# A change to a kernel

A Trainium2 kernel in raw Bass. Each change is traced through the code before it is run; then its result is given, and at the end why.

## The inputs

From the reference program:

~~~python
D_MODEL = 1024
BATCH = 1
SEQ = 128
DEPTH = 2
DEC_BATCH = 1
DEC_SEQ = 1024
PAST_LEN = 128
GRID_W = 64
N_RET_LAYERS = (DEPTH + 1) // 2
N_ATT_LAYERS = DEPTH // 2
HY_W = D_MODEL // 2
HY_EMB = 33
HY_BANDS = (HY_EMB - 1) // 2
HY_FF = 64
HY_TARGET = 1e-2
HY_FAST = 0.3
HY_SLOW = 1.5
RET_W = D_MODEL // 2
RET_HEADS = 4
RET_HEAD_DIM = RET_W // RET_HEADS
RET_CHUNK = 128
DIFF_HEADS = 8
DIFF_HEAD_DIM = D_MODEL // (2 * DIFF_HEADS)
Q_BLOCK = 128
ROPE_BASE = 10000.0
N_EXPERTS = 16
EC_FACTOR = 2
EXPERT_FF = 1024
EVEN_IN = 3 * HY_W + 4 * RET_W
EPS = 1e-6
kernel_name = "hyena_retnet_diffattn_ec_diffusion_step"
~~~

The reference program's inputs, by name, type and shape:

~~~text
x_prompt: float32 [1, 128, 1024]
x_sample: float32 [1, 1024, 1024]
state_ret: float32 [1, 1, 2, 4, 128, 128]
cache_k: float32 [1, 1, 128, 8, 128]
cache_v: float32 [1, 1, 128, 8, 128]
c: float32 [1, 1024]
c_ctx: float32 [1024]
w_mod: float32 [2, 1024, 6144]
b_mod: float32 [2, 6144]
norm1_g: float32 [2, 1024]
norm2_g: float32 [2, 1024]
w_in_even: float32 [1, 1024, 3584]
hy_short_w: float32 [1, 3, 1536]
hy_short_b: float32 [1, 1536]
hy_f1_w: float32 [1, 33, 64]
hy_f1_b: float32 [1, 64]
hy_freq1: float32 [1, 64]
hy_f2_w: float32 [1, 64, 64]
hy_f2_b: float32 [1, 64]
hy_freq2: float32 [1, 64]
hy_f3_w: float32 [1, 64, 2048]
hy_bias: float32 [1, 2, 512]
ret_decay: float32 [1, 2, 4]
w_out_even: float32 [1, 1024, 1024]
w_in_odd: float32 [1, 1024, 3072]
lam_q1: float32 [1, 64]
lam_k1: float32 [1, 64]
lam_q2: float32 [1, 64]
lam_k2: float32 [1, 64]
subln_g: float32 [1, 128]
w_out_odd: float32 [1, 1024, 1024]
moe_router: float32 [2, 1024, 16]
moe_wg: float32 [2, 16, 1024, 1024]
moe_wu: float32 [2, 16, 1024, 1024]
moe_wd: float32 [2, 16, 1024, 1024]
final_g: float32 [1024]
~~~

## The kernel

This version passes the check below. Parts that the changes do not touch are left out, as marked.

~~~python
from contextlib import ExitStack
import itertools
import math
import numpy as np
import concourse.bass as bass
from concourse import mybir
ALU = mybir.AluOpType
ACT = mybir.ActivationFunctionType
AX = mybir.AxisListType
F32 = mybir.dt.float32
I32 = mybir.dt.int32
U32 = mybir.dt.uint32
P = 128
D = 1024
DK = D // P
LAT, CTX = 1024, 128
NT = LAT + CTX
T = NT // P
# ... lines 19 to 21 left out
NE = 16
CAPL, CAPC = 2 * LAT // NE, 2 * CTX // NE
CAP = CAPL + CAPC
EPS = 1e-6
# ... lines 26 to 30 left out
def tables():
# ... lines 32 to 70 left out
    small = np.zeros((P, 16))
    small[:, 0] = P - 1 - i
    small[:, 1] = i
    small[:, 12] = i % 32 == 0
    small[:, 13] = i % 32 == 1
    small[:, 2:11] = i[:, None] + P * np.arange(T)[None, :]
    t["small"] = small
    t["ident"] = np.eye(P)
    t["pick"] = i[:, None] % 32 == np.arange(NE)[None, :]
# ... lines 80 to 89 left out
def build(nc, a, out, tab):
    with ExitStack() as ctx:
        def sb(name, shape, dt=F32):
            return ctx.enter_context(nc.sbuf_tensor(name, shape, dt))
        made = {}
# ... lines 95 to 111 stand in the diff
                   "a.kt": ("r.kt", T), "a.s": ("r.stmm", 16), "a.t": ("r.sc", T), "a.pv": ("h.x", 8),
                   "a.ckT": ("r.ktev", T), "a.tev": ("r.oev", T), "a.e": ("h.vtev", 24), "h.xt": ("f.h3", 36), "h.cx": ("f.abs", 36), "h.cs": ("f.acc", 18), "f.f3w": ("f.ones", 1),
                   "h.Y": ("f.taps", 36), "h.uw": ("f.dftmm", 18), "h.yc": ("f.sum", 2), "h.xh": ("f.fold", 2),
                   "h.cxev": ("p.u", 12), "h.ycev": ("f.arg", 2), "h.yev": ("f.sin", 2), "h.u0b": ("f.hb", 16),
                   "a.nm": ("r.sm", T), "a.a": ("r.qf", 8), "a.oev": ("r.on", T), "a.var": ("r.var", 1)}
        def common(name):
            head, _, tail = name.partition(".")
# ... lines 119 to 125 stand in the diff
                made[name] = ctx.enter_context(nc.semaphore(name))
            return made[name]
        ahead = {"e.dn": 1, "e.to": 1, "e.rows": 1, "e.hid": 1, "e.scattered": 1}
        def at(name, value):
            base, off, name = common(name)
            return s(base), value + off + ahead.get(name, 0)
        ring = sb("ring", [P, NS, U])
        hT = sb("hT", [P, DK * NT])
        yT = sb("yT", [P, DK * NT])
        big = sb("big", [P, 2 * T * D])
        misc = sb("misc", [P, 2048])
        ident = sb("ident_sb", [P, P])
        colA = sb("colA", [P, P])
        colB = sb("colB", [P, 80])
        modc = sb("modc", [P, 2, 48, 2])
        amul = sb("amul", [P, 2, 2, 8, 2])
        scond = sb("scond", [P, 8, 2])
        tmp16 = sb("tmp16", [P, 8, 2])
        small = sb("small_sb", [P, 16])
        stat = sb("stat", [P, 3, T])
        cdft = sb("cdft", [P, 4, P])
        fcol = sb("fcol", [64, 4])
        dk = sb("dk", [P, 5, 8])
        kdec = sb("kdec", [P, 2, 4])
# ... lines 150 to 155 stand in the diff
        ps = ctx.enter_context(nc.psum_tensor("ps", [P, 8, 512], F32))
        def bank(b, n=1):
            return ps[:, b:b + n, :].rearrange("p b n -> p (b n)")
        xd = nc.dram_tensor("x_res", [LAT, D], F32, kind="Internal").ap()
        xcd = nc.dram_tensor("x_res_ctx", [CTX, D], F32, kind="Internal").ap()
        xn_d = nc.dram_tensor("x_normed", [LAT, D], F32, kind="Internal").ap()
# ... lines 162 to 164 left out
        aftd = nc.dram_tensor("aff_t", [NE, LAT], F32, kind="Internal").ap()
# ... lines 166 to 174 left out
        for o in range(2):
            hy_units.append([unit(tab["fwd4"]),
                             unit(kd[o, 0], ("f.spec_out", 64 * 4 * (o + 1))), unit(kd[o, 1], None),
                             unit(tab["inv4"])])
# ... lines 179 to 197 left out
        hTv = hT[:, :].rearrange("p (k t) -> p k t", k=DK)
        yTv = yT[:, :].rearrange("p (k t) -> p k t", k=DK)
        X = big[:, 0:T * D].rearrange("p (t d) -> p t d", t=T)
        XN = big[:, T * D:2 * T * D].rearrange("p (t d) -> p t d", t=T)
# ... lines 202 to 272 left out
        oc = hT[:, 2048:4096].rearrange("p (d n) -> p d n", d=DK)
# ... lines 274 to 280 left out
        aff = yT[:, 0:144].rearrange("p (t e) -> p t e", t=T)
        affm = yT[:, 144:288].rearrange("p (t e) -> p t e", t=T)
        affT = yT[0:NE, 512:512 + NT]
# ... lines 284 to 290 left out
        iota = yT[:, 1920:2048]
        outT = yT[:, 3456:4480].rearrange("p (k c) -> p k c", k=8)
        onehot = yT[:, 4480:5504].rearrange("p (t n) -> p t n", t=8)
        ctxb = yT[:, 5504:7552].rearrange("p (e n) -> p e n", e=NE)
# ... lines 295 to 306 stand in the diff
            start_plan += [("sine", i, 0), ("mod", next(mods), 0)]
        for o in range(2):
            for j in range(2 * T):
                start_plan.append(("tap", o, j))
                if j % 3 == 2:
                    start_plan.append(("mod", next(mods), 0))
            start_plan.append(("sum", o, 0))
# ... lines 314 to 317 left out
        assert next(mods, None) is None
        even_jobs = ([(even_units[g], "N", t) for t in sum(at_first, ()) for g in range(2)]
                     + [(even_units[2], "T", c) for c in range(4)] + [(even_units[3], "T", c) for c in range(4)]
                     + [(even_units[4 + c // 4], "T", c % 4) for c in range(12)])
        odd_jobs = ([(odd_units[0], "N", t) for t in sum(by_three, ())]
# ... lines 323 to 350 left out
        def _(sp):
# ... lines 352 to 364 left out
            def experts(l):
                base = exp_units[l]
# ... lines 367 to 405 left out
        def _(pool):
            def ld(dst, src, name):
                pool.dma_start(dst, src).then_inc(s(name), 16)
# ... lines 409 to 461 left out
            def hyena():
# ... lines 463 to 483 left out
                for i in range(8):
                    if i < 7:
                        context(i + 1)
                    if 2 <= i < 6:
# ... lines 488 to 490 left out
                        ld(zT[1][:, i - 2, :], ud[8 + i - 2], "h.u2")
            hyena()
            def after_mixer(l):
                pool.wait_ge(*at(f"m{l}.big_free", 1))
                if l == 0:
                    load_x(a["x_sample"][0], a["x_prompt"][0])
# ... lines 497 to 502 stand in the diff
                            continue
                        pool.wait_ge(*at(f"o{l}.x", 2 * (t + 1)))
                        pool.dma_start(xd[t * P:(t + 1) * P, :], X[:, t, :]).then_inc(s(f"o{l}.x_out"), 16)
# ... lines 506 to 513 stand in the diff
                    for t in tiles:
                        if t == 8:
                            continue
                        pool.wait_ge(*at(f"n2{l}.xn", t + 1))
                        pool.dma_start(xn_d[t * P:(t + 1) * P, :], XN[:, t, :]).then_inc(s(f"o{l}.xn_out"), 16)
            def experts(l):
                m = f"e{l}."
                pool.wait_ge(*at(m + "affT", 2))
                pool.dma_start(aftd, affT[:, 0:LAT]).then_inc(s(m + "aft_out"), 16)
# ... lines 523 to 553 left out
            pool.wait_ge(*at("e0.xctx", 2))
            pool.dma_start(xcd, X[:, 8, :]).then_inc(s("x8.stored"), 16)
# ... lines 556 to 576 left out
            def norm_head(ch, h):
                pool.wait_ge(*at("a.var", h + 1))
# ... lines 579 to 600 left out
            for t in range(T):
                pool.wait_ge(*at("z.y", t + 1))
                dst = out[1][0, t * P:(t + 1) * P, :] if t < 8 else out[0][0]
                pool.dma_start(dst, XN[:, t, :]).then_inc(s("out"), 16)
# ... lines 605 to 607 left out
        def _(pe):
            pe.sem_inc(s("e.to"), ahead["e.to"])
            mm = nc.tensor.matmul
            tr = nc.tensor.transpose
            pe.wait_ge(*at("c.rows", 16 * 9))
            pe.wait_ge(*at("c.ident", 16))
            tr(ps[:, 0, 0:P], big[:, 0:P], ident[:, :]).then_inc(s("c.colT"), 1)
            tr(ps[:, 1, 0:73], big[0:73, P:2 * P], ident[0:73, 0:73]).then_inc(s("c.colT"), 1)
# ... lines 616 to 625 left out
            pe.wait_ge(*at("c.small", 32))
# ... lines 627 to 644 left out
            def sums(o):
# ... lines 646 to 648 left out
                i.then_inc(s("f.sum"), 1)
            for kind, o, j in start_plan:
# ... lines 651 to 667 left out
                elif kind == "dft":
# ... lines 669 to 680 left out
                    for half in range(2):
                        out_ = ps[:, b + half, :]
                        if j == 8:
                            i = mm(out_, cdft[:, half, :], FS[:, 8, half, :], start=True, stop=True)
                        elif j % 2 == 0:
                            for n in range(2):
                                i = mm(out_, fwd_even[f][:, 2 * half + n, kt * P:(kt + 1) * P],
                                       FS[:, 2 * half + n, f, :], start=n == 0, stop=n == 1)
                        else:
                            k = 2 * half + kt
                            for n in range(4):
                                i = mm(out_, fwd_odd[f][:, n, k * P:(k + 1) * P], FS[:, 4 + n, f, :],
# ... lines 693 to 711 stand in the diff
                if j >= 2:
                    pe.wait_ge(*at(p + "ev", j - 1))
                b = 3 * (j % 2)
                w = slot(n).rearrange("p (k n) -> p k n", k=DK)
                for k in range(DK):
                    if kind == "T":
                        for g in range(3):
                            i = mm(ps[:, b + g, 0:384], w[:, k, c * P:(c + 1) * P],
                                   hTv[:, k, g * 384:(g + 1) * 384], start=k == 0, stop=k == DK - 1)
                    else:
                        i = mm(ps[:, b, :], hTv[:, k, c * P:(c + 1) * P], w[:, k, :],
                               start=k == 0, stop=k == DK - 1)
                i.then_inc(s(p + "mm"), 1)
            def norm_project(p, groups, pj, jobs, per):
                tiles = sum(groups, ())
                for j, t in enumerate(tiles):
                    pe.wait_ge(*at(p + "xn", j + 1))
                    if j >= 2:
                        pe.wait_ge(*at(p + "evA", j - 1))
                        pe.wait_ge(*at(p + "evD", j - 1))
                    for c in range(DK):
                        i = tr(ps[:, 4 + 2 * (j % 2) + c // 4, (c % 4) * P:(c % 4 + 1) * P],
                               XN[:, t, c * P:(c + 1) * P], ident[:, :])
                        if c % 4 == 3:
                            i.then_inc(s(p + ("tA", "tD")[c // 4]), 1)
                    if j:
                        pe.wait_ge(*at(p + "evA", j))
                        pe.wait_ge(*at(p + "evD", j))
                        for g in range(per):
                            job(pj, jobs, per * (j - 1) + g)
                pe.wait_ge(*at(p + "evA", T))
                pe.wait_ge(*at(p + "evD", T))
# ... lines 744 to 765 left out
            def forward(i):
# ... lines 767 to 784 left out
                ins.then_inc(s("h.cx"), 1)
# ... lines 786 to 849 left out
            def hyena():
                def back(i):
# ... lines 852 to 856 left out
                    mm(ps[:, 6, 0:P], specc[:, i % 2, 1, :], cdft[:, 3, :], start=False, stop=True).then_inc(s("h.yc"), 1)
# ... lines 858 to 891 left out
            def gate_part(l, j, b=7):
                g, half = j // 2, j % 2
                if b == 7 and j:
                    pe.wait_ge(*at(f"o{l}.gev", j))
                for c in range(4):
                    i = mm(ps[:, b, c * P:(c + 1) * P], modc[:, l, 16 + 4 * half + c, g:g + 1].to_broadcast([P, P]),
                           ident[:, :], start=True, stop=True)
                i.then_inc(s(f"o{l}.g"), 1)
            def out_part(l, j, ks, first, last):
                n = (oute_units, outo_units)[l][j % 2]
                landed(pe, n)
                w = slot(n).rearrange("p (k n) -> p k n", k=DK)
                for k in ks:
                    i = mm(ps[:, j % 4, :], yTv[:, k, (j // 2) * P:(j // 2 + 1) * P], w[:, k, :],
# ... lines 906 to 911 stand in the diff
                    for j in range(4):
                        gate_part(l, j, 4 + j)
                for j in range(2 * T):
# ... lines 915 to 935 stand in the diff
                           pick.rearrange("p (o e) -> p o e", o=1).to_broadcast([P, 8, NE]), start=True, stop=True)
                i.then_inc(s(m + "lg"), 1)
                pe.wait_ge(*at(m + "aff", 1))
                for t in range(T):
                    i = tr(ps[0:NE, 1 + t // 4, (t % 4) * P:(t % 4 + 1) * P], aff[:, t, :], ident[:, :])
                    if t in (3, 7, 8):
                        i.then_inc(s(m + "at"), 1)
                def all_rows(e):
                    return ident[0:NE, e:e + 1].to_broadcast([NE, P])
                pe.wait_ge(*at(m + "affT", 2))
                for h in range(2):
                    i = mm(ps[:, 5 + h, :], all_rows(0), affT[:, 512 * h:512 * h + 512], start=True, stop=True)
                i.then_inc(s(m + "cast"), 1)
                pe.wait_ge(*at(m + "affT", 3))
                for e in range(NE):
                    i = mm(ps[:, e // 4, (e % 4) * P:(e % 4 + 1) * P], all_rows(e), affT[:, LAT:NT],
                           start=True, stop=True)
                    if e % 4 == 3:
                        i.then_inc(s(m + "cb"), 1)
# ... lines 955 to 963 left out
                def context_in(g, ks, bk):
                    e0, n = ctx_groups[g]
# ... lines 966 to 969 left out
                    i.then_inc(s(m + "cx"), 1)
# ... lines 971 to 984 left out
                for e in range(NE):
# ... lines 986 to 989 left out
                    for f in range(8):
# ... lines 991 to 1007 left out
                        if f == 7 and not more:
# ... lines 1009 to 1012 left out
                            i.then_inc(s(m + "c0"), 1)
# ... lines 1014 to 1057 left out
                for half in range(2):
                    pe.wait_ge(*at(m + "c1ev", half + 1))
                    hs = slice(512 * half, 512 * half + 512)
                    mm(ps[:, 3 + half, :], gcT[:, 0, :], octr[:, 0, hs], start=True, stop=False)
                    mm(ps[:, 3 + half, :], gcT[:, 1, :], octr[:, 1, hs], start=False, stop=True).then_inc(s(m + "cm"), 1)
                pe.wait_ge(*at(m + "rows", NE))
                pe.wait_ge(*at(m + "xctx", 2))
            def attention():
# ... lines 1066 to 1095 left out
                def turn(src, before, nt, first=True, ninth=True, oev=None):
# ... lines 1097 to 1104 left out
                    if ninth and nt == 9:
                        pe.wait_ge(*at("a.tev", before + 1))
                        tr(ps[:, 6, 0:P], src(8), ident[:, :]).then_inc(s("a.t"), 1)
# ... lines 1108 to 1141 left out
                pe.sem_inc(s(f"slot{swap_unit % NS}_free"), 1)
            pe.wait_ge(*at("f.spec", 18))
            pe.wait_ge(*at("mod.colev", len(mod_units)))
            norm_project("n10.", at_first, "p.", even_jobs, 2)
# ... lines 1146 to 1157 stand in the diff
            act.sem_inc(s("e.dn"), ahead["e.dn"])
            A = nc.scalar.activation
            def give_back(n):
                act.sem_inc(s(f"slot{n % NS}_free"), 1)
# ... lines 1162 to 1164 left out
            for kind, o, j in start_plan:
# ... lines 1166 to 1173 left out
                elif kind == "mod":
# ... lines 1175 to 1178 left out
                    A(mrow[o % 2], ps[:, 6, :], ACT.Copy).then_inc(s("mod.rowev"), 1)
            def norm(p, l, n, x_ready, groups=by_three, rows=None):
                def columns(js):
                    for j in js:
                        t = groups[j // 3][j % 3]
                        act.wait_ge(*at(p + "tA", j + 1))
                        g = int(t == 8)
                        for c in range(4):
                            i = A(hTv[:, c, t * P:(t + 1) * P], ps[:, 2 * (j % 4) if rows is None else 4 + 2 * (j % 2), c * P:(c + 1) * P],
                                  ACT.Identity, scale=amul[:, l, n, c, g:g + 1], bias=modc[:, l, 24 * n + c, g:g + 1])
                        i.then_inc(s(p + "evA"), 1)
                if rows is not None:
                    for k, tiles in enumerate(groups):
                        for t in tiles:
                            act.wait_ge(*x_ready(t))
                            A(XN[:, t, :], X[:, t, :], ACT.Square, accum_out=stat[:, 0, t:t + 1]).then_inc(s(p + "ssq"), 1)
                        act.wait_ge(*at(p + "var", k + 1))
                        A(stat[:, 2, tiles[0]:tiles[0] + 3], stat[:, 1, tiles[0]:tiles[0] + 3], ACT.Sqrt
                          ).then_inc(s(p + "std"), 1)
                        if k == 0:
                            columns(range(2))
                    for j in range(2, T):
                        rows(j - 2)
                        columns((j,))
                    rows(T - 2)
                    rows(T - 1)
                    return
                for k, tiles in enumerate(groups):
# ... lines 1207 to 1219 stand in the diff
                act.wait_ge(*at("r.d", 2))
                A(dk[:, 3, :], dk[:, 1, :], ACT.Ln).then_inc(s("r.da"), 1)
                act.wait_ge(*at("r.d", 3))
                A(cdec[:, :], dk[:, 0, :], ACT.Exp, scale=float(P)).then_inc(s("r.da"), 1)
# ... lines 1224 to 1227 left out
            def even_job(j):
# ... lines 1229 to 1234 left out
                if j < 18 and j % 2 == 0:
                    i = A(vtok[:, t, :], ps[:, b, :], ACT.Copy)
                elif j < 18:
                    i = A(gtok[:, t, :], ps[:, b, :], ACT.Silu)
                elif j < 26:
                    dst = (qT if j < 22 else kT)[:, t, :].rearrange("p (g t) -> p g t", g=3)
                    i = A(dst, three, ACT.Copy, scale=1.0 if j < 22 else float(P) ** -0.5)
# ... lines 1242 to 1267 left out
            def turned(i):
                for u, n in enumerate((512, 512, P)):
                    act.wait_ge(*at("h.vt", 3 * i + u + 1))
                    if u == 0 and i >= 6:
                        act.wait_ge(*at("h.x", i - 3))
                        act.wait_ge(*at("h.cx", i - 3))
                    A(vt[i][:, 512 * u:512 * u + n], ps[:, 6 + u % 2, 0:n], ACT.Copy).then_inc(s("h.vtev"), 1)
# ... lines 1275 to 1283 left out
            def context(i):
                act.wait_ge(*at("h.cx", i + 1))
                if i >= 2:
                    act.wait_ge(*at("h.cs", i - 1))
                A(xcev[:, i % 2], ps[:, 7, 0:2 * P].rearrange("p (f c) -> p f c", f=2), ACT.Copy).then_inc(s("h.cxev"), 1)
            def retention():
                for t in range(T):
                    act.wait_ge(*at("r.kt", t + 1))
                    A(ktok[:, t, :], ps[:, 6 + t % 2, :], ACT.Copy).then_inc(s("r.ktev"), 1)
                for c in range(T):
                    act.wait_ge(*at("r.o", c + 1))
                    act.wait_ge(*at("r.vd", min(9 + c + 1, 16)))
                    A(vtok[:, c, :], ps[:, 4 + c % 2, :], ACT.Copy).then_inc(s("r.oev"), 1)
                act.wait_ge(*at("r.var", 1))
                A(gstf[:, 108:144], gstf[:, 108:144], ACT.Sqrt).then_inc(s("r.std"), 1)
                turned(0)
                context(0)
                for t in range(T):
                    act.wait_ge(*at("r.ot", t + 1))
                    A(yTv[:, 4:8, t * P:(t + 1) * P], ps[:, 6 + t % 2, :].rearrange("p (h n) -> p h n", h=RH),
                      ACT.Copy).then_inc(s("r.otev"), 1)
            def hyena():
                def convolved(i):
# ... lines 1307 to 1309 left out
                    A(dst[:, LAT:NT], ps[:, 6, 0:P], ACT.Copy).then_inc(s("h.ycev"), 1)
                    act.wait_ge(*at("h.y", i + 1))
                    A(dst[:, 0:LAT].rearrange("p (m r) -> p r m", r=4),
                      ps[:, 4:6, :].rearrange("p b (r m) -> p (b r) m", r=2), ACT.Copy).then_inc(s("h.yev"), 1)
# ... lines 1314 to 1324 left out
            def gate_rows(l):
                for g in range(2):
                    for half in range(2):
                        act.wait_ge(*at(f"o{l}.g", 2 * g + half + 1))
                        A(grow[:, g, half * 512:(half + 1) * 512], ps[:, 4 + 2 * g + half if l else 7, :], ACT.Copy
                          ).then_inc(s(f"o{l}.gev"), 1)
# ... lines 1331 to 1339 stand in the diff
                    act.wait_ge(*at(m + "at", g + 1))
                    w = 512 if g < 2 else P
                    A(affT[:, 512 * g:512 * g + w], ps[0:NE, 1 + g, 0:w], ACT.Copy).then_inc(s(m + "affT"), 1)
                for g in range(4):
                    act.wait_ge(*at(m + "cb", g + 1))
                    A(ctxb[:, 4 * g:4 * g + 4, :], ps[:, g, :].rearrange("p (e n) -> p e n", e=4), ACT.Copy
                      ).then_inc(s(m + "cbev"), 1)
                def found_out(e):
                    act.wait_ge(*at(m + "fr", e + 1))
                    A(found_rows, ps[:, 7, 0:P], ACT.Copy).then_inc(s(m + "frev"), 1)
                def context_in(g, ks, bk, n_done):
                    e0, n = ctx_groups[g]
                    w = n * CAPC
                    act.wait_ge(*at(m + "cx", n_done + 1))
                    for j, k in enumerate(ks):
                        i = A(xc[:, e0:e0 + n, k, :], ps[:, bk, j * w:(j + 1) * w].rearrange("p (e c) -> p e c", e=n),
                              ACT.Identity, scale=amul[:, l, 1, k, 1:2], bias=modc[:, l, 24 + k, 1:2])
                    i.then_inc(s(m + "cxev"), 1)
                found_out(0)
                context_in(0, range(DK), 4, 0)
                for e in range(NE):
# ... lines 1361 to 1374 left out
                    if e == NE - 1:
                        act.wait_ge(*at(m + "c0", 1))
                        A(gcT, ps[:, 7, 0:2 * P].rearrange("p (g n) -> p g n", g=2), ACT.Copy).then_inc(s(m + "c0ev"), 1)
                        for h in range(2):
                            A(octr[:, 0, 512 * h:512 * h + 512], ps[:, h, :], ACT.Copy).then_inc(s(m + "c0ev"), 1)
                    act.wait_ge(*at(m + "to", e))
                    for d in range(8):
# ... lines 1382 to 1384 left out
                        A(outT[:, d, :], ps[:, 3 + d % 2, 0:CAPL], ACT.Copy,
                          scale=modc[:, l, 40 + d, 0:1])
                        A(oc[:, d, CAPC * e:CAPC * e + CAPC], ps[:, 3 + d % 2, CAPL:CAP], ACT.Copy,
                          scale=modc[:, l, 40 + d, 1:2]).then_inc(s(m + "dn"), 1)
                for h in range(2):
                    act.wait_ge(*at(m + "c1", h + 1))
                    A(octr[:, 1, 512 * h:512 * h + 512], ps[:, h, :], ACT.Copy).then_inc(s(m + "c1ev"), 1)
            def attention():
                act.wait_ge(*at("a.kt", 1))
                for g in range(2):
                    A(eb[:, 1, 0, g * 512:(g + 1) * 512], ps[:, 6 + g, :], ACT.Copy).then_inc(s("a.kctx"), 1)
# ... lines 1396 to 1400 left out
                def exps(n):
# ... lines 1402 to 1405 left out
                    for m in range(2):
                        act.wait_ge(*at("a.nm", 2 * n + m + 1))
                        c = (n % 4) * 8
                        A(eb[:, n % 2, m, 0:w], bank(3 * m, 3)[:, 0:w], ACT.Exp,
                          bias=gstf[:, c + 2 + m:c + 3 + m], accum_out=gstf[:, c + 4 + m:c + 5 + m]
                          ).then_inc(s("a.e"), 1)
                def evacuate(dst, before, nt, **kw):
                    for g in range((nt + 3) // 4):
                        w = min(512, nt * P - 512 * g)
                        act.wait_ge(*at("a.t", before + g + 1))
                        A(dst(512 * g, w), ps[:, 6 + g % 2, 0:w], ACT.Copy, **kw).then_inc(s("a.tev"), 1)
# ... lines 1417 to 1420 left out
                for n, (h, q) in enumerate(steps):
# ... lines 1422 to 1427 left out
                    if q == head_step and h:
                        evacuate(lambda o, w: yTv[:, h - 1, o:o + w], done, 9, scale=lamc[:, 6:7])
                        done = head_tev[h - 1]
                evacuate(lambda o, w: yTv[:, AH - 1, o:o + w], done, 9, scale=lamc[:, 6:7])
            act.wait_ge(*at("f.dftmm", 18))
            norm("n10.", 0, 0, lambda t: at(f"x{t}.landed", 16), at_first, even_rows)
            decays()
            for j in range(18, len(even_jobs)):
# ... lines 1436 to 1442 stand in the diff
            for j in range(T, len(odd_jobs)):
# ... lines 1444 to 1450 stand in the diff
        def _(dve):
            ts, tt, stt = nc.vector.tensor_scalar, nc.vector.tensor_tensor, nc.vector.scalar_tensor_tensor
            cp, rec, ms = nc.vector.tensor_copy, nc.vector.reciprocal, nc.vector.memset
            ch = Chain(dve, "dve.chain")
# ... lines 1455 to 1472 left out
            def sine_layer(i):
# ... lines 1474 to 1481 left out
                ts(harg, harg, 3.1415925, -3.1415925, ALU.min, ALU.max).then_inc(s("f.arg"), 1)
# ... lines 1483 to 1500 left out
            for kind, o, j in start_plan:
# ... lines 1502 to 1516 left out
                elif kind == "sum":
                    add_taps(o, 8)
                    first_taps(8)
                    dve.wait_ge(*at("f.sum", o + 1))
                    ch(ts(facc, ps[:, 4:6, :], EPS, None, ALU.add))
                    rec(facc, facc).then_inc(s("f.fold"), 1)
# ... lines 1523 to 1562 left out
            def rstd(p, k, tiles):
                sl = slice(tiles[0], tiles[0] + 3)
                dve.wait_ge(*at(p + "ssq", 3 * (k + 1)))
                ts(stat[:, 1, sl], stat[:, 0, sl], 1.0 / D, EPS, ALU.mult, ALU.add).then_inc(s(p + "var"), 1)
                dve.wait_ge(*at(p + "std", k + 1))
                ch(rec(stat[:, 1, sl], stat[:, 2, sl]))
            def normed(p, k, tiles):
                rstd(p, k, tiles)
                for t in tiles:
                    ts(XN[:, t, :], X[:, t, :], stat[:, 1, t:t + 1], None, ALU.mult).then_inc(s(p + "xn"), 1)
            def norm(p, l, n, groups=by_three, begin=0, early=False):
                def columns(js):
                    for j in js:
                        t = groups[j // 3][j % 3]
                        dve.wait_ge(*at(p + "tD", j + 1))
                        g = int(t == 8)
                        for c in range(4, 8):
                            i = ts(hTv[:, c, t * P:(t + 1) * P],
                                   ps[:, 5 + 2 * (j % 2) if early else 2 * (j % 4) + 1, (c - 4) * P:(c - 3) * P],
                                   amul[:, l, n, c, g:g + 1], modc[:, l, 24 * n + c, g:g + 1], ALU.mult, ALU.add)
                        i.then_inc(s(p + "evD"), 1)
                if early:
                    normed(p, 0, groups[0])
                    columns(range(2))
                    normed(p, 1, groups[1])
                    normed(p, 2, groups[2])
                    columns(range(2, T))
                    return
                for k in range(begin, 2):
                    normed(p, k, groups[k])
                columns(range(3))
                normed(p, 2, groups[2])
                columns(range(3, T))
            heads = lambda x: x.rearrange("p (h n) -> p h n", h=RH)
            def decays():
                dve.wait_ge(*at("r.tab", 16 * 6))
                dve.wait_ge(*at("c.small", 32))
# ... lines 1600 to 1605 left out
                ts(dk[:, 4, :], dk[:, 1, :], -1.0, None, ALU.add).then_inc(s("r.d"), 1)
# ... lines 1607 to 1614 left out
                for d in range(2):
                    ts(kdec[:, d, :], dk[:, 0, 4 * d:4 * d + 4], small[:, d:d + 1], None, ALU.mult)
                    for h in range(RH):
                        lg = dk[:, 0, 4 * d + h:4 * d + h + 1]
# ... lines 1619 to 1644 left out
            def retention():
# ... lines 1646 to 1708 left out
                ts(gstf[:, 108:144], gmv[:, :, 1], EPS, None, ALU.add).then_inc(s("r.var"), 1)
                dve.wait_ge(*at("r.std", 1))
# ... lines 1711 to 1718 left out
            def hyena():
# ... lines 1720 to 1757 left out
                def sums(i):
                    y2, g = yb[i % 2].rearrange("p (g e f c) -> p g e f c", g=2, e=2, f=2), spec[i % 3]
                    dve.wait_ge(*at("h.cx", min(i + 2, 8)))
# ... lines 1761 to 1772 left out
                for i in range(8):
                    item(i)
                    sums(i)
                    if i >= 2:
# ... lines 1777 to 1782 stand in the diff
                for t in range(T):
                    g = int(t == 8)
                    dve.wait_ge(*at(f"x{t}.landed", 16 * (2 + 2 * l if t < 8 else 2 + l)))
                    for half in range(2):
                        hs = slice(512 * half, 512 * half + 512)
# ... lines 1788 to 1799 stand in the diff
                wide = lambda x: x.rearrange("p (t o) -> p t o", o=1).to_broadcast([P, T, NE])
                ch(nc.vector.tensor_reduce(rowmax[:, 0, :], lg, AX.X, ALU.max))
                tt(affm, lg, wide(rowmax[:, 0, :]), ALU.subtract).then_inc(s(m + "sub"), 1)
                dve.wait_ge(*at(m + "exp", 1))
                ch(nc.vector.tensor_reduce(rowmax[:, 1, :], affm, AX.X, ALU.add))
                ch(rec(rowmax[:, 1, :], rowmax[:, 1, :]))
                tt(aff, affm, wide(rowmax[:, 1, :]), ALU.mult).then_inc(s(m + "aff"), 1)
                dve.wait_ge(*at(m + "aff", 1))
                for b in range(2):
                    cp(tg[:, b, :, 0], small[:, 2:10])
                ch(ms(cnt, 0.0))
                def column(b, e):
                    ch(cp(tg[:, b, :, 1:2], aff[:, 0:8, e:e + 1]))
                def rank_tile(row, b, t):
                    mine = tg[:, b, t, 1:2]
                    t0 = P * t
                    if t0:
                        ch.raised(ts(junk[:, 0:t0], row[:, 0:t0], mine, 0.0, ALU.is_ge, ALU.add,
                                     accum_out=cnt[:, t, 0:1]))
                    ch.raised(ts(junk[:, t0:LAT], row[:, t0:LAT], mine, 0.0, ALU.is_gt, ALU.add,
                                 accum_out=cnt[:, t, 1:2]))
                    ch(stt(eqjunk, row[:, t0:t0 + P], mine, lower, ALU.is_equal, ALU.mult,
                           accum_out=cnt[:, t, 2:3]))
                def finish_rank(n):
                    nc.vector.tensor_reduce(rank, cnt, AX.X, ALU.add).then_inc(s(m + "ranked"), 1)
# ... lines 1825 to 1833 left out
                def context_ranks(g):
                    e0, n = ctx_groups[g]
# ... lines 1836 to 1851 left out
                def columns_in(e):
# ... lines 1853 to 1856 left out
                    for bk in range(2):
                        dve.wait_ge(*at(m + "ti", 2 * e + bk + 1))
# ... lines 1859 to 1862 left out
                dve.wait_ge(*at(m + "cast", 1))
# ... lines 1864 to 1874 left out
                for e in range(NE):
# ... lines 1876 to 1899 left out
                    ts(orow[e % 2], bank(5, 2), gate[:, e % 2, 0:1], None, ALU.mult).then_inc(s(m + "rows"), 1)
                for half in range(2):
                    hs = slice(512 * half, 512 * half + 512)
                    dve.wait_ge(*at(m + "cm", half + 1))
                    tt(X[:, 8, hs], X[:, 8, hs], ps[:, 3 + half, :], ALU.add).then_inc(s(m + "xctx"), 1)
# ... lines 1905 to 1917 left out
            def attention():
# ... lines 1919 to 1926 left out
                def mix(n):
# ... lines 1928 to 1933 left out
                    e0, e1 = eb[:, n % 2, 0, 0:w], eb[:, n % 2, 1, 0:w]
                    stt(e0, e1, gstf[:, c + 7:c + 8], e0, ALU.mult, ALU.add).then_inc(s("a.a"), 1)
# ... lines 1936 to 1938 left out
                for n, (h, q) in enumerate(steps):
# ... lines 1940 to 1948 left out
                    ts(o[:, q, :], ps[:, 7, 0:P], gstf[:, r:r + 1], None, ALU.mult).then_inc(s("a.oev"), 1)
                    dve.wait_ge(*at("a.oev", n + 1))
                    ch(stt(junk2, o[:, q, :], 1.0, o[:, q, :], ALU.mult, ALU.mult, accum_out=gstf[:, 36 + q:37 + q]))
                    if q == 8:
                        if h:
                            dve.wait_ge(*at("a.on", h))
                        ch(ts(gstf[:, 48:57], gstf[:, 36:45], 1.0 / P, EPS, ALU.mult, ALU.add))
                        ts(gstf[:, 60:69].bitcast(I32), gstf[:, 48:57].bitcast(I32), 1, None, ALU.arith_shift_right
                           ).then_inc(s("a.var"), 1)
                        dve.wait_ge(*at("a.var", h + 1))
                dve.wait_ge(*at("a.on", AH))
                dve.sem_inc(s("m1.big_free"), 1)
            norm("n10.", 0, 0, at_first, early=True)
            decays()
            short_conv()
            retention()
            hyena()
# ... lines 1966 to 1978 stand in the diff
                rstd("z.", k, tiles)
                for t in tiles:
                    stt(XN[:, t, :], X[:, t, :], stat[:, 1, t:t + 1], misc[:, 0:1024], ALU.mult, ALU.mult
                        ).then_inc(s("z.y"), 1)
_OUTS = [(1, CTX, D), (1, LAT, D), (1, 1, 2, RH, P, P), (1, 1, CTX, AH, P), (1, 1, CTX, AH, P)]
def kernel(**inputs):
# ... lines 1985 to 1987 left out
    arrays, a, tab = {}, {}, {}
# ... lines 1989 to 1991 left out
    for name, v in tables().items():
        arrays["tab_" + name] = v
        tab[name] = nc.dram_tensor("tab_" + name, v.shape, F32, kind="ExternalInput").ap()
    out = [nc.dram_tensor(f"out_{i}", shape, F32, kind="ExternalOutput").ap() for i, shape in enumerate(_OUTS)]
    build(nc, a, out, tab)
    r = run_bass_kernel_spmd(nc, [arrays], core_ids=[0])
    return tuple(r.results[0][f"out_{i}"] for i in range(len(_OUTS)))
~~~

## The check

Each version is built for the chip and then run in the instruction-level simulator with its race detector on. The run must end, and the outputs must be finite and agree with the reference within bounds. A version can fail by a data race, a semaphore race, a deadlock, NaN or inf, wrong values, a read of memory that it has not written, or a refusal by the build. The simulator fills memory that was never written with NaN and refuses most reads of bytes that still belong to an earlier tile.

## Change 1, to the kernel above

~~~diff
--- before.py
+++ after.py
@@ -95,17 +95,17 @@
         shared = {"n10.": ("n.", 0), "n20.": ("n.", 1), "n11.": ("n.", 2), "n21.": ("n.", 3), "z.": ("n.", 4),
                   "o0.": ("o.", 0), "o1.": ("o.", 1), "e0.": ("e.", 0), "e1.": ("e.", 1),
                   "m0.": ("m.", 0), "m1.": ("m.", 1)}
-        adds = {"n.ssq": T, "n.var": 3, "n.std": 3, "n.xn": T, "n.tA": T, "n.tD": T, "n.evA": T, "n.evD": T,
+        adds = {"n.ssq": T, "n.var": (0, 3, 7, 10, 14), "n.std": (0, 3, 7, 10, 14), "n.xn": T, "n.tA": T, "n.tD": T, "n.evA": T, "n.evD": T,
                 "n.y": 0, "n.g": 0,
                 "o.g": 4, "o.gev": 4, "o.mm": 2 * T, "o.x": 2 * T, "o.x_out": 16 * 8, "o.xn_out": 16 * 8,
                 "m.big_free": 1,
-                "e.tab": 64, "e.lg": 4, "e.lpart": 3, "e.sub": 1, "e.exp": 1, "e.aff": 1, "e.at": 3, "e.affT": 3,
+                "e.tab": 48, "c.small": 16, "e.lg": 4, "e.lpart": 3, "e.sub": 1, "e.exp": 1, "e.aff": 1, "e.at": 3, "e.affT": 3,
                 "e.aft_out": 16, "e.bc0": 7 * 16, "e.bc1": 8 * 16, "e.oh": NE, "e.ranked": NE, "e.ix": NE,
                 "e.pe_ctx": 15, "e.act_ctx": 14, "e.dve_ctx": 4,
                 "e.fr": NE, "e.frev": NE, "e.idx": NE, "e.xs0": 8 * 16, "e.xs1": 8 * 16, "e.ti": 2 * NE, "e.te": 2 * NE,
                 "e.gu": 8 * NE, "e.sg": 8 * NE, "e.hid": 8 * NE, "e.d": 8 * NE, "e.dn": 8 * NE,
                 "e.to": NE, "e.rows": NE, "e.added": 16 * NE, "e.scattered": NE}
-        carried = {"e.cast": ("e.pe_ctx", 0), "e.cb": ("e.pe_ctx", 1), "e.cx": ("e.pe_ctx", 5), "e.c0": ("e.pe_ctx", 10),
+        carried = {"e.rw": ("c.small", 32), "e.cast": ("e.pe_ctx", 0), "e.cb": ("e.pe_ctx", 1), "e.cx": ("e.pe_ctx", 5), "e.c0": ("e.pe_ctx", 10),
                    "e.c1": ("e.pe_ctx", 11), "e.cm": ("e.pe_ctx", 13),
                    "e.cbev": ("e.act_ctx", 0), "e.cxev": ("e.act_ctx", 4), "e.c0ev": ("e.act_ctx", 9),
                    "e.c1ev": ("e.act_ctx", 12), "e.coh": ("e.dve_ctx", 0), "e.xctx": ("e.dve_ctx", 2),
@@ -119,7 +119,8 @@
             pre, k = shared.get(head + ".", (head + ".", 0))
             name = pre + tail if _ else name
             base, off = carried.get(name, (name, 0))
-            return base, off + (k * adds[base] if k else 0), name
+            each = adds[base] if k else 0
+            return base, off + (each[k] if isinstance(each, tuple) else k * each), name
         def s(name):
             name = common(name)[0]
             if name not in made:
@@ -150,6 +151,7 @@
         cdec = sb("cdec", [P, 8])
         gst = sb("gst", [P, 3, T * 8])
         lamc = sb("lamc", [P, 8])
+        rw = cdft[:, 0, :]
         gstf = gst[:, :, :].rearrange("p a t -> p (a t)")
         ones = gstf[:, 0:P]
         gmv = gstf[:, 0:72].rearrange("p (j c) -> p j c", c=2)
@@ -295,12 +297,14 @@
         junk = yT[:, 7552:8576]
         eqjunk = yT[:, 8576:8704]
         found_rows = yT[:, 8704:8832]
-        rw = yT[:, 2048:2176]
         pick = yT[:, 2176:2192]
         lpart = yT[:, 2304:2304 + NT]
         ctx_groups = ((0, 4), (4, 12))
         by_three = ((0, 1, 2), (3, 4, 5), (6, 7, 8))
         at_first = ((6, 7, 8), (0, 1, 2), (3, 4, 5))
+        second_norm_groups = ((0, 1, 2), (3, 4, 5), (6, 7), (8,))
+        turn_behind = {8: 0, 9: 1, 10: 2, 14: 3, 15: 4, 16: 5}
+        turn_bank = (4, 4, 4, 4, 4, 4, 2, 4, 0)
         mods = iter(range(len(mod_units)))
         start_plan = []
         for i in range(2):
@@ -497,6 +501,10 @@
                 else:
                     pool.wait_ge(*at("x8.stored", 16))
                     load_x(xd, xcd)
+                if l:
+                    pool.wait_ge(*at("e0.lg", 4))
+                ld(rw.rearrange("p (k e) -> p k e", k=DK),
+                   a["moe_router"][l].rearrange("(k p) e -> p k e", p=P), f"e{l}.rw")
                 for tiles in by_three:
                     for t in tiles:
                         if t == 8:
@@ -506,8 +514,6 @@
                     if tiles[0] == 6:
                         pool.wait_ge(*at(f"o{l}.mm", 18))
                         m = f"e{l}."
-                        ld(rw.rearrange("p (k e) -> p k e", k=DK),
-                           a["moe_router"][l].rearrange("(k p) e -> p k e", p=P), m + "tab")
                         ld(pick, tab["pick"], m + "tab")
                         ld(lower, tab["lower"], m + "tab")
                         ld(iota, tab["iota"], m + "tab")
@@ -693,19 +699,26 @@
                                        start=n == 0, stop=n == 3)
                     i.then_inc(s("f.dftmm"), 1)
             mod_cols(len(mod_units) - 1)
-            def norm(p, groups=by_three):
-                for j, t in enumerate(sum(groups, ())):
-                    pe.wait_ge(*at(p + "xn", j + 1))
-                    if j >= 4:
-                        pe.wait_ge(*at(p + "evA", j - 3))
-                        pe.wait_ge(*at(p + "evD", j - 3))
-                    for c in range(DK):
-                        i = tr(ps[:, 2 * (j % 4) + c // 4, (c % 4) * P:(c % 4 + 1) * P],
-                               XN[:, t, c * P:(c + 1) * P], ident[:, :])
-                        if c % 4 == 3:
-                            i.then_inc(s(p + ("tA", "tD")[c // 4]), 1)
-                pe.wait_ge(*at(p + "evA", T))
-                pe.wait_ge(*at(p + "evD", T))
+            def turn_tile(p, j):
+                pe.wait_ge(*at(p + "xn", j + 1))
+                if j:
+                    pe.wait_ge(*at(p + "evA", j if j < 6 else 6))
+                    pe.wait_ge(*at(p + "evD", j if j < 6 else 6))
+                for c in range(DK):
+                    i = tr(ps[:, turn_bank[j] + c // 4, (c % 4) * P:(c % 4 + 1) * P],
+                           XN[:, j, c * P:(c + 1) * P], ident[:, :])
+                    if c % 4 == 3:
+                        i.then_inc(s(p + ("tA", "tD")[c // 4]), 1)
+            def logits(l, j, bk):
+                p, m = f"n2{l}.", f"e{l}."
+                pe.wait_ge(*at(m + "rw", 16))
+                pe.wait_ge(*at(p + "evA", 3 * j + 3))
+                pe.wait_ge(*at(p + "evD", 3 * j + 3))
+                for k in range(DK):
+                    g, wide = k % 4, 32 if k < 4 else NE
+                    i = mm(ps[32 * g:32 * g + wide, bk, 0:384], rw[:, NE * k:NE * k + wide],
+                           hTv[:, k, 384 * j:384 * (j + 1)], start=k < 4, stop=k >= 4, tile_position=(0, 32 * g))
+                i.then_inc(s(m + "lg"), 1)
             def job(p, jobs, j):
                 n, kind, c = jobs[j]
                 landed(pe, n)
@@ -906,6 +919,13 @@
                            start=first and k == ks[0], stop=last and k == ks[-1])
                 if last:
                     i.then_inc(s(f"o{l}.mm"), 1)
+            def second_norm_behind(l, j):
+                if j == 8:
+                    pe.wait_ge(*at(f"o{l}.gev", 4))
+                if j in turn_behind:
+                    turn_tile(f"n2{l}.", turn_behind[j])
+                if j == 11:
+                    logits(l, 0, 6)
             def out_project(l, us):
                 p = f"o{l}."
                 if l:
@@ -915,21 +935,22 @@
                     if j >= 4:
                         pe.wait_ge(*at(p + "x", j - 3))
                     out_part(l, j, range(4) if l == 0 and j < 4 else range(DK), l == 1 or j >= 4, True)
+                    second_norm_behind(l, j)
+                pe.wait_ge(*at(p + "x", 2 * T - 2))
+                turn_tile(f"n2{l}.", 6)
+                turn_tile(f"n2{l}.", 7)
+                logits(l, 1, 7)
                 pe.wait_ge(*at(p + "mm", 2 * T))
                 for n in us:
                     pe.sem_inc(s(f"slot{n % NS}_free"), 1)
                 pe.wait_ge(*at(p + "x", 2 * T))
-                pe.wait_ge(*at(p + "gev", 4))
+                turn_tile(f"n2{l}.", 8)
+                pe.wait_ge(*at(f"e{l}.lpart", 1))
+                logits(l, 2, 6)
             def experts(l):
                 m = f"e{l}."
                 base = exp_units[l]
-                pe.wait_ge(*at(m + "tab", 64))
-                for j in range(3):
-                    for k in range(DK):
-                        g, wide = k % 4, 32 if k < 4 else NE
-                        i = mm(ps[32 * g:32 * g + wide, j, 0:384], rw[:, NE * k:NE * k + wide],
-                               hTv[:, k, 384 * j:384 * (j + 1)], start=k < 4, stop=k >= 4, tile_position=(0, 32 * g))
-                    i.then_inc(s(m + "lg"), 1)
+                pe.wait_ge(*at(m + "tab", 48))
                 pe.wait_ge(*at(m + "lpart", 3))
                 for t in range(T):
                     i = mm(ps[:, 3 + t // 4, (t % 4) * P:(t % 4 + 1) * P], lpart[:, t * P:(t + 1) * P],
@@ -1146,12 +1167,10 @@
             retention()
             hyena()
             out_project(0, oute_units)
-            norm("n20.")
             experts(0)
             norm_project("n11.", by_three, "q.", odd_jobs, 1)
             attention()
             out_project(1, outo_units)
-            norm("n21.")
             experts(1)
         @block.scalar
         def _(act):
@@ -1207,13 +1226,54 @@
                     for t in tiles:
                         act.wait_ge(*x_ready(t))
                         A(XN[:, t, :], X[:, t, :], ACT.Square, accum_out=stat[:, 0, t:t + 1]).then_inc(s(p + "ssq"), 1)
-                    if k == 2 and l is not None:
-                        columns(range(3))
                     act.wait_ge(*at(p + "var", k + 1))
                     A(stat[:, 2, tiles[0]:tiles[0] + 3], stat[:, 1, tiles[0]:tiles[0] + 3], ACT.Sqrt
                       ).then_inc(s(p + "std"), 1)
-                if l is not None:
-                    columns(range(3, T))
+            def second_norm(l):
+                p, m = f"n2{l}.", f"e{l}."
+                def square(t):
+                    act.wait_ge(*at(f"o{l}.x", 2 * t + 2))
+                    A(XN[:, t, :], X[:, t, :], ACT.Square, accum_out=stat[:, 0, t:t + 1]).then_inc(s(p + "ssq"), 1)
+                def root(k):
+                    sl = slice(second_norm_groups[k][0], second_norm_groups[k][-1] + 1)
+                    act.wait_ge(*at(p + "var", k + 1))
+                    A(stat[:, 2, sl], stat[:, 1, sl], ACT.Sqrt).then_inc(s(p + "std"), 1)
+                def columns(t):
+                    act.wait_ge(*at(p + "tA", t + 1))
+                    g = int(t == 8)
+                    for c in range(4):
+                        i = A(hTv[:, c, t * P:(t + 1) * P], ps[:, turn_bank[t], c * P:(c + 1) * P],
+                              ACT.Identity, scale=amul[:, l, 1, c, g:g + 1], bias=modc[:, l, 24 + c, g:g + 1])
+                    i.then_inc(s(p + "evA"), 1)
+                def parts(j):
+                    act.wait_ge(*at(f"o{l}.mm", 2 * T))
+                    act.wait_ge(*at(m + "lg", j + 1))
+                    A(lpart[:, 384 * j:384 * (j + 1)], ps[:, (6, 7, 6)[j], 0:384], ACT.Copy).then_inc(s(m + "lpart"), 1)
+                square(0)
+                square(1)
+                square(2)
+                root(0)
+                square(3)
+                columns(0)
+                square(4)
+                columns(1)
+                columns(2)
+                square(5)
+                root(1)
+                square(6)
+                columns(3)
+                square(7)
+                columns(4)
+                root(2)
+                columns(5)
+                columns(6)
+                square(8)
+                columns(7)
+                root(3)
+                parts(0)
+                parts(1)
+                columns(8)
+                parts(2)
             def decays():
                 act.wait_ge(*at("r.d", 1))
                 A(dk[:, 2, :], dk[:, 1, :], ACT.Exp, scale=-1.0).then_inc(s("r.da"), 1)
@@ -1331,9 +1391,6 @@
             def experts(l):
                 m = f"e{l}."
                 base = exp_units[l]
-                for j in range(3):
-                    act.wait_ge(*at(m + "lg", j + 1))
-                    A(lpart[:, 384 * j:384 * (j + 1)], ps[:, j, 0:384], ACT.Copy).then_inc(s(m + "lpart"), 1)
                 act.wait_ge(*at(m + "sub", 1))
                 A(affm, affm, ACT.Exp).then_inc(s(m + "exp"), 1)
                 for g in range(3):
@@ -1436,7 +1493,7 @@
                 even_job(j)
             retention()
             hyena()
-            norm("n20.", 0, 1, lambda t: at("o0.x", 2 * t + 2))
+            second_norm(0)
             experts(0)
             norm("n11.", 1, 0, lambda t: at(f"x{t}.landed", 48) if t < 8 else at("e0.xctx", 2),
                  rows=odd_job)
@@ -1444,7 +1501,7 @@
                 odd_job(j)
             attention()
             gate_rows(1)
-            norm("n21.", 1, 1, lambda t: at("o1.x", 2 * t + 2))
+            second_norm(1)
             experts(1)
             norm("z.", None, 0, lambda t: at(f"x{t}.landed", 80) if t < 8 else at("e1.xctx", 2))
         @block.vector
@@ -1777,6 +1834,23 @@
                         gated(i - 2)
                 gated(6)
                 gated(7)
+            def second_normed(l, k):
+                p, tiles = f"n2{l}.", second_norm_groups[k]
+                sl = slice(tiles[0], tiles[-1] + 1)
+                dve.wait_ge(*at(p + "ssq", tiles[-1] + 1))
+                ts(stat[:, 1, sl], stat[:, 0, sl], 1.0 / D, EPS, ALU.mult, ALU.add).then_inc(s(p + "var"), 1)
+                dve.wait_ge(*at(p + "std", k + 1))
+                ch(rec(stat[:, 1, sl], stat[:, 2, sl]))
+                for t in tiles:
+                    ts(XN[:, t, :], X[:, t, :], stat[:, 1, t:t + 1], None, ALU.mult).then_inc(s(p + "xn"), 1)
+            def second_columns(l, t):
+                p = f"n2{l}."
+                dve.wait_ge(*at(p + "tD", t + 1))
+                g = int(t == 8)
+                for c in range(4, 8):
+                    i = ts(hTv[:, c, t * P:(t + 1) * P], ps[:, turn_bank[t] + 1, (c - 4) * P:(c - 3) * P],
+                           amul[:, l, 1, c, g:g + 1], modc[:, l, 24 + c, g:g + 1], ALU.mult, ALU.add)
+                i.then_inc(s(p + "evD"), 1)
             def out_project(l):
                 p = f"o{l}."
                 dve.wait_ge(*at(p + "gev", 4))
@@ -1788,12 +1862,22 @@
                         dve.wait_ge(*at(p + "mm", 2 * t + half + 1))
                         ch(tt(XN[:, t, hs], ps[:, (2 * t + half) % 4, :], grow[:, g, hs], ALU.mult))
                         tt(X[:, t, hs], X[:, t, hs], XN[:, t, hs], ALU.add).then_inc(s(p + "x"), 1)
-                    if t in (3, 6):
-                        normed(f"n2{l}.", t // 3 - 1, by_three[t // 3 - 1])
+                        j = 2 * t + half
+                        if j in (7, 13):
+                            second_normed(l, j // 7 - 1)
+                        if j == 16:
+                            second_normed(l, 2)
+                        if j in turn_behind:
+                            second_columns(l, turn_behind[j])
+                second_columns(l, 6)
+                second_normed(l, 3)
+                second_columns(l, 7)
+                second_columns(l, 8)
             def experts(l):
                 m = f"e{l}."
-                dve.wait_ge(*at(m + "tab", 64))
+                dve.wait_ge(*at(m + "tab", 48))
                 dve.wait_ge(*at(f"n2{l}.evD", T))
+                dve.wait_ge(*at(m + "lpart", 2))
                 ms(ps[:, 7, 0:P], 0.0)
                 dve.wait_ge(*at(m + "lg", 4))
                 lg = bank(3, 3).rearrange("p (t e) -> p t e", e=P)[:, 0:T, 0:NE]
@@ -1966,13 +2050,11 @@
             dve.wait_ge(*at("h.z", 8))
             dve.sem_inc(s("m0.big_free"), 1)
             out_project(0)
-            norm("n20.", 0, 1, begin=2)
             experts(0)
             norm("n11.", 1, 0, early=True)
             rope()
             attention()
             out_project(1)
-            norm("n21.", 1, 1, begin=2)
             experts(1)
             dve.wait_ge(*at("z.g", 16))
             for k, tiles in enumerate(by_three):
~~~

### Trace

1. Hunks in order.
 - `adds`: `n.var`/`n.std` become tuples (0,3,7,10,14); `e.tab` 64→48; `c.small` 16 is new. `carried` gains `e.rw` on `c.small`, offset 32.
 - `common()` indexes tuples.
 - `rw` moves from yT[2048:2176] to `cdft[:, 0, :]`; three tables of groups, turns and banks are added.
 - Pool: the router load moves to just after `load_x`, with an `e0.lg` wait for l=1.
 - PE: `norm` is replaced by `turn_tile` (banks 4/5, 2/3, 0/1) and `logits` (banks 6, 7, 6), interleaved in `out_project`; `experts` loses its logits loop.
 - ACT: `second_norm` replaces `norm("n2x")`, and `parts` replaces the lpart copies.
 - DVE: `second_normed` and `second_columns` run inside `out_project`; `experts` waits `tab` 48 and `lpart` 2.

2. Counts. `n.var` per phase: n10 3, n20 4, n11 3, n21 4, z 3. The prefixes are 0,3,7,10,14, which is the tuple. For k=0, `each` is 0, so the tuple branch is not taken and the offset is 0. `second_norm_groups` has four groups, with tiles 3+3+2+1=9, so `ssq` and `xn` stay at T. `e.tab` now has pick, lower and iota = 48; layer 1 waits 96. The counts close.

3. `e.rw`. `at("e0.rw",16)` is c.small ≥ 48 and `at("e1.rw",16)` is ≥ 64. Can the new +16 satisfy an old wait of 32 early? The start-up waits on PE and in DVE `decays` precede `dve.sem_inc(s("m0.big_free"), 1)` causally, and Pool issues the load only after `pool.wait_ge(*at(f"m{l}.big_free", 1))`. The second load follows `e0.lg` 4, which PE raises after its ≥48 waits. Each router load is the only DMA in flight on `c.small` at its time, so for these loads the Trainium skill's DMA warning about two sharing one semaphore is not met.

4. `rw` bytes. Is `cdft[:, 0, :]` still read by the Hyena context transforms when the load lands? DVE `sums` waits `h.cx` up to 8, the increments on PE's forward transforms, and DVE then reaches `h.z` 8 and `big_free`. The back transform printed reads `cdft[:, 3, :]`, outside the overwritten row. In layer 1, `e0.lg` 4 comes after all three layer-0 logits groups. The TensorE page says matmuls complete in program order, so those reads are over. The widest slice is `rw[:, 48:80]`, the last `rw[:, 112:128]`; both are inside 128 columns. Other users of cdft in left-out lines cannot be seen.

5. First trips, l=0. PE j=0..7 put outputs in banks j%4, waiting `x` j-3 from j=4. DVE at j=7 enters `second_normed(l,0)`: it waits ssq 3. ACT squares 0..2 need x 2, 4, 6, all raised. `root(0)` takes var 1 and gives std 1; DVE raises xn 1..3. PE j=8 issues its product, waits gev 4, then turns tile 0 into banks 4,5. DVE j=8 waits mm 9, issued before the turn, then `second_columns(0)` waits tD 1. ACT `square(3)` needs x 8, which is there, then `columns(0)`.

6. Does ACT `square(4)` before `columns(1)` close a cycle? It needs x 10, DVE's j=9, which needs mm 10. PE issues that before `turn_tile(1)`, and DVE raises x before `second_columns(1)`. `turn_tile(1)` needs evA 1 and evD 1, both earlier. No cycle.

7. Middle trips. j=10 turns tile 2 (evA 2). j=11 issues output 11, then `logits(l,0,6)` waits evA/evD 3; ACT's `columns(2)` comes before `square(5)`, whose x 12 needs only mm 12. After j=13 DVE waits ssq 6 (`square(5)`), var 2 and std 2. j=14 turns tile 3. ACT `square(6)` needs x 14, `columns(3)`, then `square(7)` needs x 16, from mm 16 issued before `turn_tile(4)`. These close.

8. Last trips. DVE at j=16 waits ssq 8: squares 6 and 7 come before ACT `columns(4)`. ACT's `root(2)` follows `columns(4)`, whose tA 5 needs xn 5 and evA/evD 4, all raised. Then xn 7, 8 and `second_columns(5)`. PE issues output 17, waits x 16, turns 6, turns 7. DVE after `second_columns(6)` waits ssq 9. ACT does `columns(6)`, `square(8)` (x 18), `columns(7)` (tA 8, from a turn needing only evA/evD 6), `root(3)`. So DVE gets std 4 and raises xn 9. PE raises lg 1, 2 without evD 8. `turn_tile(8)` then runs; ACT `parts(0)`, `parts(1)`, `columns(8)`; PE gets lpart 1 and evA/evD 9 for the last logits; `parts(2)` gets lg 3. No deadlock.

9. PSUM. Tiles 0..5 share banks 4,5, and each turn waits evA/evD j, so the previous readers are finished. Tile 6 in banks 2,3 follows outputs 14,15, read by x 16. Tile 7 in 4,5 waits 6, covering tile 5. Tile 8 in 0,1 waits x 18, covering outputs 16,17. Logits 0 in bank 6 and 2 again in 6: lpart 1 stands between. Logits 1 in bank 7: layer 0 gates use bank 7 and layer 1 gates 4..7, all read by gev 4, awaited at j=8. DVE's `ms(ps[:, 7, 0:P], 0.0)` now meets ACT's read of bank 7, and `lpart` 2 closes that. The pick products in banks 3..5 follow evA/evD 9 and lpart 3. No bank × quadrant meets two engines.

10. Accumulation in the logits: each group's k<4 writes a whole 32-partition quadrant with start; k≥4 adds 16 partitions. The PSUM page's start clears only the quadrants written, so four column groups in one bank are independent. All 128 partitions are written before `parts` reads them.

11. lpart is yT[2304:3456], part of `yTv`, which out-projection still reads. `parts` waits `o.mm` 18, so every such read is over. This also separates the pick/lower/iota loads, still behind `o.mm` 18.

12. hT is now written from j=8 instead of after x 18. Output products read `yTv` and ring slots, not hT. Logits read columns 384j..384j+383 while later tiles write other columns. Left-out aliases of hT could matter: `grow`'s definition is not printed. The mixer's own PE reads precede the products of `out_project` in PE order.

13. DVE same-engine reads: the Vector page warns that the DRAIN after every DVE op does not order them. X[t] is read after ssq, which ACT raised after x 2t+2, so the write is complete. The reciprocal goes through `ch`. XN is written by ACT after x and by DVE after ssq. Pool's XN stores wait xn t+1.

14. Remaining callers: ACT `norm` without rows now serves only z, which has no columns; `n11` and `n10` use the rows branch. DVE's `early` branch is untouched. The removed end-of-norm evA/evD waits are replaced in the last `logits`, the removed final gev wait by j=8.

15. No fault was met. The riskiest access is the router load over `cdft[:, 0, :]`, closed by `pool.wait_ge(*at(f"m{l}.big_free", 1))` and, for layer 1, `e0.lg` 4. The interleave has no cycle. The residue is unseen aliasing of hT or cdft. The forecast is that the version should pass.

Verdict before the run: it passes the check (chance of passing: 82 in 100).

### Result

The version failed with a data race.

~~~text
RaceCondition: Single-core race (core 0)
WRITE(stat) without proper synchronization with prior op WRITE(stat) which is DVE instruction #822, but this WRITE is only synchronized with DVE instructions through #820.
Prior Instruction I-21249 : DVE TensorScalarPtr wait:S[n.ssq]>=12 out=[dt.float32@stat_set+9:[[27, 128], [1, 3]]] in=[dt.float32@stat_set:[[27, 128], [1, 3]], 0.0009765625, 0.000001] op0=AluOpType.mult reverse0=False op1=AluOpType.add reverse1=False apply_transpose=False is_tensor_scalar_addr=False is_scalar_tensor_tensor=False is_tensor_tensor_scan=False negate_second_output=False  update:S[n.var]++1
Current Instruction I-21251 : DVE Reciprocal wait:S[n.std]>=4 out=[dt.float32@stat_set+9:[[27, 128], [1, 3]]] in=[dt.float32@stat_set+18:[[27, 128], [1, 3]]]  update:S[dve.chain]++1
~~~

## Trying a fix

The message names two DVE writes of `stat[:, 1, 0:3]`: a TensorScalarPtr after `n.ssq` 12 and a Reciprocal waiting for `n.std` 4. In phase `n20.` these are 9 + 3 and 3 + 1, so both belong to group 0. The added line `second_normed(l, j // 7 - 1)` is called for `j in (7, 13)`, and both 7 // 7 - 1 and 13 // 7 - 1 are 0. Group 0 therefore runs twice and group 1 never. On the second call `n.std` 4 already stands from `root(0)`, so that wait orders the reciprocal behind nothing new; #820 is likely known from the `ch` wait. Step 7 of the trace assumed `ssq` 6, `var` 2 and `std` 2 here. A repair must select group 1 at 13. Changing the index supplies that; a further wait would leave tiles 3 to 5 without their norm. The same line serves both layers.

~~~diff
--- before.py
+++ after.py
@@ -1865,5 +1865,5 @@
                         j = 2 * t + half
                         if j in (7, 13):
-                            second_normed(l, j // 7 - 1)
+                            second_normed(l, j // 6 - 1)
                         if j == 16:
                             second_normed(l, 2)
~~~

The divisor 6 gives group 0 at 7 and group 1 at 13. Group 1 then waits `ssq` 6 and `std` 2, raised by `square(5)` and `root(1)`, and raises `xn` 4 to 6 before the turns of tiles 3 to 5. With groups 2 and 3 this gives four `var` increments and nine `xn`. No cycle shows in the later turns. The remaining risk is a fault that the early stop hid, chiefly an unprinted alias of hT or cdft. Chance of passing: 85 in 100.

The patched version passed the check.

The run passed, and it bears out the cause: `j // 6 - 1` gives 0 at 7 and 1 at 13, so each group is normalised once and the reciprocal waits for its own `Sqrt`. The patch cures the fault, adds no wait and gives up no overlap. The patched version was not run on a chip. The forecast's unprinted alias of hT or cdft did not show in this run.

## Why change 1 failed

The deciding rule comes from the message and the code: a wait that was already met before the prior write orders nothing after that write. The order had rested on one `n.var` and one `n.std` increment for each group, and the replaced `t // 3 - 1` at t of 3 and 6 picked groups 0 and 1, once each. A chip would be harmed too: tiles 3 to 5 of `XN` keep ACT's `Square` output, yet the repeated group's three `n.xn` increments let PE turn them. The code settles those wrong values; no run shows them.

The trace in hindsight. Step 7 went wrong: "After j=13 DVE waits ssq 6 (`square(5)`), var 2 and std 2." It took the second call to be group 1 and never worked out `j // 7 - 1` at 13, though the diff prints it.

Step 2's counts could not expose the error: groups 0 and 1 both have three tiles, so a repeat of group 0 still gives nine `n.xn` and four `n.var` increments.

Step 13's claim that DVE writes `XN` after the matching squares fails for tiles 3 to 5, which DVE's normalisation never writes. Its remark that the reciprocal "goes through `ch`" did not ask what orders it after `ts`. Step 8's finding of no deadlock is not what failed: the repeated group raises the same `n.var` and `n.xn` counts that the waits need. The pass in step 15 rested on step 7's reading of the group, which holds only in the patched version.

To carry over. When a loop is reshaped and a group index is computed from the loop variable, evaluate the expression at every trigger value and check that each group comes up once. Totals of semaphore increments can balance even when one group repeats and another of equal size is skipped.
